# A change to a kernel

A Trainium2 kernel in Tile. Each change is traced through the code before it is run; then its result is given, and at the end why.

## The inputs

From the reference program:

~~~python
D_MODEL = 1024
BATCH = 1
SEQ = 256
DEPTH = 2
N_EVEN = (DEPTH + 1) // 2
N_ODD = DEPTH // 2
D_PLE = 256
EPS = 1e-6
CONV_GROUPS = 8
CONV_GROUP_DIM = 64
CONV_DIM = CONV_GROUPS * CONV_GROUP_DIM
CONV_WIDTH = 3
GMLP_HEADS = 8
GMLP_HEAD_DIM = 64
GMLP_DIM = GMLP_HEADS * GMLP_HEAD_DIM
GMLP_CHUNK = 128
EVEN_IN = 3 * CONV_DIM + 2 * GMLP_DIM
EVEN_MIX = CONV_DIM + GMLP_DIM
MLA_HEADS = 8
MLA_NOPE = 64
MLA_ROPE = 32
MLA_V = 64
MLA_QK = MLA_NOPE + MLA_ROPE
Q_LORA = 384
KV_LORA = 256
ROPE_THETA = 10000.0
ATTN_BLOCK = 128
MLSTM_HEADS = 4
MLSTM_QK = 64
MLSTM_V = 128
MLSTM_CHUNK = 64
ODD_IN = Q_LORA + KV_LORA + MLA_ROPE + 2 * MLSTM_HEADS * MLSTM_QK + 2 * MLSTM_HEADS * MLSTM_V + 2 * MLSTM_HEADS
ODD_MIX = MLA_HEADS * MLA_V + MLSTM_HEADS * MLSTM_V
D_FF = -(-8 * D_MODEL // (3 * 256)) * 256
DEPTH_2 = 1
N_MIXERS = 4
CONV_WIDTH_2 = 31
HGRN_EXPAND = 128
HGRN_HEADS = D_MODEL // HGRN_EXPAND
HGRN_CHUNK = 64
POOL_WINDOWS = (2, 4, 8, 16)
SB_HEADS = 16
def setup_inputs(seed=0):
    out = dict(first_inputs(seed))
    for name, value in second_inputs(seed + 1).items():
        if name != "x":
            out[name + "_2"] = value
    return out
def setup_inputs(seed=0):
    import zlib
    import numpy as np
    out = dict(_drawn_inputs(seed))
    spreads = {}
    factors = {'g_ple': 4.353,
     'ev_g_v': 3.758,
     'od_g_qa': 8.0,
     'od_g_kva': 8.0,
     'od_g_q': 8.0,
     'od_g_k': 8.0,
     'od_g_mh': 4.839,
     'ada_b_2': 5.266,
     'norm_mix_g_2': 8.0,
     'norm_ffn_g_2': 5.127,
     'conv_b_in_2': 8.0,
     'conv_b_dw_2': 8.0,
     'conv_ln_g_2': 8.0,
     'conv_ln_b_2': 8.0,
     'moe_b_rg_2': 8.0,
     'moe_b_re_2': 22.256}
    for name, (base, spread) in spreads.items():
        noise = np.random.default_rng([zlib.crc32(name.encode()), seed]).standard_normal(out[name].shape)
        drawn = base * np.exp(spread * noise) if base else spread * noise
        out[name] = __import__('jax').numpy.asarray(drawn.astype(out[name].dtype))
    for name, factor in factors.items():
        out[name] = (out[name] * factor).astype(out[name].dtype)
    return out
~~~

## The kernel

This version passes the check below. Parts that the changes do not touch are left out, as marked.

~~~python
import math
from contextlib import ExitStack
import concourse.bass as bass
import concourse.tile as tile
from concourse import mybir
from concourse._compat import with_exitstack
F32 = mybir.dt.float32
F32R = mybir.dt.float32r
BF16 = mybir.dt.bfloat16
I32 = mybir.dt.int32
AF = mybir.ActivationFunctionType
ALU = mybir.AluOpType
# ... lines 13 to 15 left out
D = 1024
DFF = 2816
EPS = 1e-6
NEG = -1e30
NEXP = 32
def row_bcast(ap, n, parts=128):
    return bass.AP(tensor=ap.tensor, offset=ap.offset, ap=[[0, parts], [1, n]])
@with_exitstack
def kernel_body(ctx, tc, A, out, stop=None):
    nc = tc.nc
    V, S, T, G, SP = nc.vector, nc.scalar, nc.tensor, nc.gpsimd, nc.sync
    ctx.enter_context(tc.manual_schedule())
    const = ctx.enter_context(tc.tile_pool(name="const", bufs=1))
    small = ctx.enter_context(tc.tile_pool(name="small", bufs=2))
# ... lines 30 to 36 stand in the diff
    def psum(tag):
        return ps.tile([128, 512], F32, name=tag, tag=tag, bufs={"mm": 4, "tp": 2, "aux": 2}[tag])
    def act(o, i, f, scale=1.0, bias=0.0, accum_out=None):
        if accum_out is None:
            return S.activation(o, i, f, bias=bias, scale=scale)
        return S.activation(o, i, f, bias=bias, scale=scale, accum_out=accum_out)
    def tt(o, a, b, op, e=None):
        return (e or V).tensor_tensor(o, a, b, op=op)
    def ts(o, a, s1, s2, op0, op1=None, e=None):
        if op1 is None:
            return (e or V).tensor_scalar(o, a, s1, None, op0=op0)
        return (e or V).tensor_scalar(o, a, s1, s2, op0=op0, op1=op1)
    def stt(o, a, s, b, op0, op1, accum_out=None):
        if accum_out is None:
            return V.scalar_tensor_tensor(o, a, s, b, op0=op0, op1=op1)
        return V.scalar_tensor_tensor(o, a, s, b, op0=op0, op1=op1, accum_out=accum_out)
# ... lines 53 to 58 stand in the diff
    pumping = [False]
    def pump(force=False):
        if pumping[0]:
            return
        pumping[0] = True
        while fills and (force or fills[0][0] <= count[0]):
            fills.pop(0)[1]()
        pumping[0] = False
    def fill(gap, fn):
        due = max(count[0], last_due[0]) + gap
        last_due[0] = due
        fills.append((due, fn))
    def flush():
        pump(force=True)
        last_due[0] = count[0]
    def mm(o, lhsT, rhs, start, stop_):
# ... lines 75 to 118 stand in the diff
    ident = const.tile([128, 128], F32, name="ident")
    G.memset(ident, 1.0)
    G.affine_select(out=ident, in_=ident, pattern=[[1, 128]], compare_op=ALU.is_equal, fill=0.0,
                    base=0, channel_multiplier=-1)
    mhalf = const.tile([128, 32], F32, name="mhalf")
    G.memset(mhalf, -0.5)
    upper = const.tile([128, 128], F32, name="upper")
    G.memset(upper, 1.0)
    G.affine_select(out=upper, in_=upper, pattern=[[1, 128]], compare_op=ALU.is_ge, fill=0.0,
                    base=0, channel_multiplier=-1)
    supper = const.tile([128, 128], F32, name="supper")
    G.memset(supper, 1.0)
    G.affine_select(out=supper, in_=supper, pattern=[[1, 128]], compare_op=ALU.is_gt, fill=0.0,
                    base=0, channel_multiplier=-1)
    cmask = const.tile([128, 256], F32, name="cmask")
    G.memset(cmask, 0.0)
    G.affine_select(out=cmask[:, 128:], in_=cmask[:, 128:], pattern=[[-1, 128]], compare_op=ALU.is_ge,
                    fill=NEG, base=0, channel_multiplier=1)
    ones = const.tile([128, 128], F32, name="ones")
    G.memset(ones, 1.0)
    col, ncol = col_plan()
    vc = const.tile([128, ncol], F32, name="vc")
    S.dma_start(vc, A["cols"])
    pos_i = const.tile([128, 2], I32, name="pos_i")
    S.dma_start(pos_i, A["pos"])
    rowp, nrow = row_plan()
    rows = const.tile([128, nrow], F32, name="rows")
    G.dma_start(rows, row_bcast(A["rows"], nrow))
# ... lines 147 to 150 left out
    l0 = ws_stack.enter_context(tc.tile_pool(name="l0", bufs=1))
# ... lines 152 to 154 left out
    def t512(name, pool, bufs=2):
# ... lines 156 to 160 left out
    G.dma_start(wsT, A["wsT"])
    gv_row = l0.tile([128, 512], F32, name="gv_row")
    G.dma_start(gv_row, row_bcast(A["g_v"], 512))
    ada_row = dram.tile([1, 6 * D], F32, name="ada_row")
    rstd = [None, None]
    junk = const.tile([128, D], BF16, name="junk")
    def power(o, i, n):
        G.tensor_tensor(o, i, mhalf[:, :n], op=ALU.pow)
    def norm_stat(h, want_half=False):
        ss = small.tile([128, 1], F32, name="ss", tag=f"ss{h}")
        act(junk, X[:, h, :], AF.Square, accum_out=ss)
        ms = small.tile([128, 1], F32, name="ms", tag=f"ms{h}")
        ts(ms, ss, 1.0 / D, EPS, MUL, ADD)
# ... lines 174 to 180 stand in the diff
            k = 4 * g + i
            act(dst[:, i, :], src[:, i, :], AF.Identity, scale=sc[:, k:k + 1],
                bias=0.0 if bi is None else bi[:, k:k + 1])
    def x_split(h, g, gcol, src, bi=None):
        xf = small.tile([128, 4, 128], F32, name="xf", tag="xf")
        affine(xf, src, g, vc[:, gcol:gcol + 8] if isinstance(gcol, int) else gcol, bi)
        sl = slice(4 * g, 4 * g + 4)
        V.tensor_copy(xTh[:, h, sl, :], xf)
        tt(xTl[:, h, sl, :], xf, xTh[:, h, sl, :].bitcast(F32), SUB)
    def x_transpose(h, g, gcol):
        tp = psum("tp").rearrange("p (k t) -> p k t", k=4)
        for i in range(4):
            k = 4 * g + i
            T.transpose(tp[:, i, :], X[:, h, k * 128:(k + 1) * 128], ident)
# ... lines 195 to 217 stand in the diff
        if by_half:
            blocks = [nxt(), nxt()]
            for h in range(2):
                pt = psum("mm")
                half_chunk(pt, n, h, blocks)
                evac(h, pt[:, :n])
            return
        pts = [psum("mm"), psum("mm")]
        for bi in range(2):
            b = nxt()
            for h in range(2):
                half_chunk(pts[h], n, h, [b], k0s=(4 * bi,), first=bi == 0, last=bi == 1)
                if bi == 1:
                    evac(h, pts[h][:, :n])
    def split_t(dst_hi, dst_lo, tp):
        act(dst_hi, tp, AF.Copy)
        tt(dst_lo, tp, dst_hi.bitcast(F32), SUB)
    def resid(h, n, pt):
        sl = X[:, h, n * 512:(n + 1) * 512]
        tt(sl, sl, pt, ADD)
    def x0_split(h, g):
        SP.dma_start(x0T[h, g], A["xT"][:, h, 4 * g:4 * g + 4, :])
        gcol = col["g_mix"] + 4 * g
        xf = small.tile([128, 4, 128], F32, name="xf", tag="xf")
        for i in range(4):
            ts(xf[:, i, :], x0T[h, g][:, i, :], vc[:, gcol + i:gcol + i + 1], None, MUL)
        sl = slice(4 * g, 4 * g + 4)
# ... lines 245 to 254 stand in the diff
        norm_stat(h)
    cact = const.tile([128, 8], F32, name="cact")
    def rope_tables():
        lp = small
        posf = lp.tile([128, 2], F32, name="posf", bufs=1)
        V.tensor_copy(posf, pos_i)
        invf = lp.tile([128, 16], F32, name="invf", bufs=1)
        for j in range(16):
            V.memset(invf[:, j:j + 1], float(bass_f32(10000.0 ** (-2.0 * j / 32))))
        ang = lp.tile([128, 2, 16], F32, name="ang", bufs=1)
        for h in range(2):
            ts(ang[:, h, :], invf, posf[:, h:h + 1], None, MUL)
        for q, shift in enumerate((0.25, 0.0)):
            kk = lp.tile([128, 2, 16], F32, name="kk", bufs=1, tag=f"kk{q}")
            ts(kk, ang, 1.0 / (2 * math.pi), shift, MUL, ADD)
            ts(kk, kk, 12582912.0, -12582912.0, ADD, ADD)
            rr = lp.tile([128, 2, 16], F32, name="rr", bufs=1, tag=f"rr{q}")
            stt(rr, kk, -6.28125, ang, MUL, ADD)
            c2 = float(bass_f32(2 * math.pi - 6.28125, 12))
            stt(rr, kk, -c2, rr, MUL, ADD)
            stt(rr, kk, -(2 * math.pi - 6.28125 - c2), rr, MUL, ADD)
            if q == 0:
                ts(rr, rr, math.pi / 2, None, ADD)
            ts(rr, rr, 3.1415925, -3.1415925, MIN, MAX)
            act(kk, rr, AF.Sin)
            for h in range(2):
                for w_, gn in enumerate((row("gq_pe"), row("gk_pe"))):
                    V_dst = rope[:, h, w_, q]
                    if q == 0:
                        tt(V_dst, gn.rearrange("p (a f) -> p a f", a=2),
                           kk[:, h:h + 1, :].to_broadcast([128, 2, 16]), MUL)
                    else:
                        stt(V_dst[:, 0:1, :], gn[:, 16:32].rearrange("p (a f) -> p a f", a=1), -1.0,
                            kk[:, h:h + 1, :], MUL, MUL)
                        tt(V_dst[:, 1:2, :], gn[:, 0:16].rearrange("p (a f) -> p a f", a=1),
                           kk[:, h:h + 1, :], MUL)
    rope = const.tile([128, 2, 2, 2, 2, 16], F32, name="rope")
    gqk = const.tile([96, 1], F32, name="gqk")
# ... lines 293 to 331 stand in the diff
            ada_steps.append((j, half))
    mx = l0
    vn = [None, None]
    gu = [None, None]
    cs = [None, None]
    zc = [None, None]
    bs = [None, None]
    zcT = mx.tile([128, 4, 258], F32, name="zcT")
    V.memset(zcT[:, :, 0:2], 0.0)
    cv = mx.tile([128, 4, 256], F32, name="cv")
    def ev_v(h, pt):
        v_ = t512("gv", mx)
        act(v_, pt, AF.Gelu_apprx_tanh, scale=rstd[h][:, 0:1])
# ... lines 345 to 348 left out
        ts(st, st, 1.0 / 64, EPS, MUL, ADD)
# ... lines 350 to 354 left out
    def ev_u(h, pt):
        u_ = t512("gu", mx)
        act(u_, pt, AF.Gelu_apprx_tanh, scale=rstd[h][:, 0:1])
        gu[h] = u_
    yb = [None, None]
    def spatial(h):
        pt = psum("aux")
# ... lines 362 to 371 left out
    def y_transpose(h, src, k0):
        t_ = psum("tp").rearrange("p (k t) -> p k t", k=4)
        for i in range(4):
            T.transpose(t_[:, i, :], src[:, i * 128:(i + 1) * 128], ident)
        split_t(yTh[:, h, k0:k0 + 4, :], yTl[:, h, k0:k0 + 4, :], t_)
    def ev_c(h, pt):
        cs[h] = t512("cs", mx)
        act(cs[h], pt, AF.Identity, scale=rstd[h][:, 0:1])
    def ev_x(h, pt):
        zc[h] = cs[h]
        stt(zc[h], pt, rstd[h][:, 0:1], cs[h], MUL, MUL)
        def tr():
            t_ = psum("tp").rearrange("p (k t) -> p k t", k=4)
            for i in range(4):
                T.transpose(t_[:, i, :], zc[h][:, i * 128:(i + 1) * 128], ident)
            act(zcT[:, :, 2 + 128 * h:130 + 128 * h], t_, AF.Copy)
            if h == 1:
                c0 = col["ev_w_conv"]
                for k in range(4):
                    ts(cv[:, k, :], zcT[:, k, 0:256], vc[:, c0 + k:c0 + k + 1], None, MUL)
                    for j in (1, 2):
                        stt(cv[:, k, :], zcT[:, k, j:j + 256], vc[:, c0 + 4 * j + k:c0 + 4 * j + k + 1],
                            cv[:, k, :], MUL, ADD)
        fill(8, tr)
    def ev_b(h, pt):
        bs[h] = t512("bs", mx)
        act(bs[h], pt, AF.Identity, scale=rstd[h][:, 0:1])
        def tr():
            t_ = psum("tp").rearrange("p (k t) -> p k t", k=4)
            for i in range(4):
                T.transpose(t_[:, i, :], bs[h][:, i * 128:(i + 1) * 128], ident)
            ya = cv[:, :, 128 * h:128 * h + 128]
            tt(ya, t_, ya, MUL)
            act(yTh[:, h, 0:4, :], ya, AF.Copy)
            tt(yTl[:, h, 0:4, :], ya, yTh[:, h, 0:4, :].bitcast(F32), SUB)
        fill(6, tr)
    dense(512, ev_v)
    dense(512, ev_u)
    for h in range(2):
        fill(12, lambda h=h: spatial(h))
    for h in range(2):
        fill(12, lambda h=h: y_transpose(h, yb[h], 4))
    dense(512, ev_c)
    dense(512, ev_x)
    dense(512, ev_b)
    def yw(h, k):
        return yTh[:, h, k, :], yTl[:, h, k, :]
    def out_proj(korder, gcol, yw, want_half=False):
        pts = {}
        for n in range(2):
            b = nxt()
            for h in range(2):
                pts[n, h] = psum("mm")
                half_chunk(pts[n, h], 512, h, [b], x_of=yw, k0s=(korder[0],), nks=(4,), last=False)
        b2 = [nxt(), nxt()]
        flush()
        for h in range(2):
            for n in range(2):
                half_chunk(pts[n, h], 512, h, [b2[n]], x_of=yw, k0s=(korder[1],), nks=(4,), first=False)
                resid(h, n, pts[n, h])
            boundary(h, gcol, want_half)
    out_proj((4, 0), col["g_ffn"], yw)
    def ffn_ple(l, end, mid=None):
        fs = ExitStack()
        ap_ = fs.enter_context(tc.tile_pool(name=f"ffn{l}", bufs=1, reuse_waits="tile"))
# ... lines 437 to 439 left out
        def a_transpose(h, src, k0, nk):
            t_ = psum("tp").rearrange("p (k t) -> p k t", k=4)
            for i in range(nk):
                T.transpose(t_[:, i, :], src[:, i * 128:(i + 1) * 128], ident)
            split_t(aTh[:, h, k0:k0 + nk, :], aTl[:, h, k0:k0 + nk, :], t_[:, :nk, :])
        def ev_gate(h, pt):
            n = pt.shape[1]
            at[h] = t512("at", ap_, 3)
            act(at[h][:, :n], pt, AF.Silu, scale=rstd[h][:, 0:1])
        def ev_up(j, h, pt):
            n = pt.shape[1]
            a_ = at[h]
            stt(a_[:, :n], pt, rstd[h][:, 0:1], a_[:, :n], MUL, MUL)
            fill(8, lambda: a_transpose(h, a_, 4 * j, n // 128))
        for j in range(FULL):
# ... lines 455 to 461 stand in the diff
            ev_up(FULL, h, pt[:, 256:512])
        dense(512, ev_both)
        pT = ap_.tile([128, 2, 2, 128], F32, name="pT", tag="at", bufs=3)
        SP.dma_start(pT, A["pT"][:, l])
        pTh = ap_.tile([128, 2, 2, 128], F32R, name="pTh", tag="at", bufs=3)
        pTl = ap_.tile([128, 2, 2, 128], F32R, name="pTl", tag="at", bufs=3)
        fill(24, lambda: split_t(pTh, pTl, pT))
        def aw(h, k):
            return aTh[:, h, k, :], aTl[:, h, k, :]
        gcol = col["g_ple"] + 8 * l
        for n in range(2):
            pts = [psum("mm"), psum("mm")]
            for bi in range(4):
                b = nxt()
                for h in range(2):
                    half_chunk(pts[h], 512, h, [b], x_of=aw, k0s=(DOWN_K[bi][0],), nks=(DOWN_K[bi][1],),
                               first=bi == 0, last=False)
            b2 = [nxt(), nxt()]
            for h in range(2):
                half_chunk(pts[h], 512, h, b2, x_of=aw, k0s=(DOWN_K[4][0], DOWN_K[5][0]), nks=(4, 4),
                           first=False)
                resid(h, n, pts[h])
                if n == 1:
                    boundary(h, gcol, want_half=True)
        ppt = ap_.tile([128, 2, D], F32, name="pp", tag="aTl")
        pp = [ppt[:, h, :] for h in range(2)]
        b = nxt()
        if mid is not None:
            mid()
        for n in range(2):
            for h in range(2):
# ... lines 493 to 511 stand in the diff
        for h in range(2):
            SP.dma_start(out[0, h * 128:(h + 1) * 128, :], X[:, h, :])
        ps_stack.close()
        dense_stack.close()
    ws_stack.close()
    if stop == "mix0":
        return dump()
    ffn_ple(0, lambda h: boundary(h, col["g_mix"] + 8, want_half=True))
    if stop == "ple0":
        return dump()
    def mixer1():
        mst = ExitStack()
        mp = mst.enter_context(tc.tile_pool(name="l1", bufs=1, reuse_waits="tile"))
        gmh = mp.tile([128, 512], F32, name="gmh")
        G.dma_start(gmh, row_bcast(A["g_mh"], 512))
# ... lines 527 to 534 left out
        za, ql, kp, mqk, kn, vv, qs, kk, mv, mo = ([None, None] for _ in range(10))
# ... lines 536 to 541 left out
        def sumsq(o, i, n):
            j_ = small.tile([128, 384], BF16, name="junk1", tag="junk1", bufs=1)
            stt(j_[:, :n], i, 1.0, i, MUL, MUL, accum_out=o)
        def lat_t(h, src, n, gcol, dh, dl):
            t_ = psum("tp").rearrange("p (k t) -> p k t", k=4)
            for i in range(n):
                T.transpose(t_[:, i, :], src[:, i * 128:(i + 1) * 128], ident)
            xf = small.tile([128, 4, 128], F32, name="xf", tag="xf")
            for i in range(n):
                act(xf[:, i, :], t_[:, i, :], AF.Identity, scale=vc[:, gcol + i:gcol + i + 1])
            V.tensor_copy(dh, xf[:, :n, :])
            tt(dl, xf[:, :n, :], dh.bitcast(F32), SUB)
        def ev_a(h, pt):
            za[h] = b2(f"za{h}")
            act(za[h][:, :296], pt, AF.Identity, scale=rstd[h][:, 0:1])
# ... lines 557 to 562 left out
            fill(8, lambda: lat_t(h, za[h], 2, col["od_g_kva"], kvh[:, h], kvl[:, h]))
        def rope_apply(o, src, w_, h, nh):
            def b(q, i=None):
                t_ = rope[:, h, w_, q]
                if i is None:
                    return t_.rearrange("p a f -> p (a f)")[:, None, :].to_broadcast([128, nh, 32])
                return t_[:, i:i + 1, :].to_broadcast([128, nh, 16])
            m_ = small.tile([128, 8, 32], F32, name="ropem", tag="ropem", bufs=1)
            tt(m_[:, :nh, 0:16], src[:, :, 16:32], b(1, 0), MUL)
            tt(m_[:, :nh, 16:32], src[:, :, 0:16], b(1, 1), MUL)
            tt(o, src, b(0), MUL)
            tt(o, o, m_[:, :nh, :], ADD)
        def ev_b(h, pt):
            ql[h] = b2(f"ql{h}")
            act(ql[h][:, :384], pt, AF.Identity, scale=rstd[h][:, 0:1])
            sumsq(stat[h][:, 2:3], ql[h][:, 0:384], 384)
            for j, n in enumerate((256, 32, 384)):
                ts(stat[h][:, j:j + 1], stat[h][:, j:j + 1], 1.0 / n, EPS, MUL, ADD)
# ... lines 581 to 583 left out
            ts(kp_[:, 0, :], za[h][:, 256:288], rq[h][:, 1:2], None, MUL)
            kp[h] = small.tile([128, 1, 32], F32, name="kp", tag=f"kp{h}", bufs=1)
            rope_apply(kp[h], kp_, 1, h, 1)
            fill(8, lambda: lat_t(h, ql[h], 3, col["od_g_qa"], qlh[h], qll[h]))
            if h == 1:
                gates()
        W = [None, None]
        mstat = {}
        def gates():
            f = gz[:, :, 4:8]
            af = small.tile([128, 2, 4], F32, name="af", bufs=1)
            ts(af, f, -1.0, None, MUL)
            tt(af, af, f, MAX)
            act(af, af, AF.Exp, scale=-1.0)
            ts(af, af, 1.0, None, ADD)
            act(af, af, AF.Ln)
            lf = small.tile([128, 2, 4], F32, name="lf", bufs=1)
            stt(lf, f, 0.0, af, MIN, SUB)
            fill(8, lambda: gates2(lf))
            for h in range(2):
                fill(10, lambda h=h: arow(h))
        def gates2(lf):
            pt = psum("aux")
            T.matmul(pt[:, 0:4], upper, lf[:, 0, :], start=True, stop=True)
            T.matmul(pt[:, 4:8], upper, lf[:, 1, :], start=True, stop=False)
            T.matmul(pt[:, 4:8], ones, lf[:, 0, :], start=False, stop=True)
            F_ = small.tile([128, 2, 4], F32, name="Fcum", bufs=1)
            V.tensor_copy(F_, pt[:, 0:8].rearrange("p (h a) -> p h a", h=2))
            a_ = small.tile([128, 2, 4], F32, name="a_", bufs=1)
            tt(a_, gz[:, :, 0:4], F_, SUB)
            mstat["F"], mstat["a"] = F_, a_
        def arow(h):
            t_ = psum("tp").rearrange("p (k t) -> p k t", k=4)
            for i in range(4):
                T.transpose(t_[:, i, :], mstat["a"][:, h, i:i + 1].to_broadcast([128, 128]), ident)
            cm = cmask[:, 128:256][:, None, :]
            if h == 0:
                W[0] = [b2("w0a", (128, 2, 128)), b2("w0b", (128, 2, 128))]
                W[1] = [b2("w1a", (128, 2, 256)), b2("w1b", (128, 2, 256))]
                for j in range(2):
                    tt(W[0][j], t_[:, 2 * j:2 * j + 2, :], cm.to_broadcast([128, 2, 128]), ADD)
                    V.tensor_copy(W[1][j][:, :, 0:128], t_[:, 2 * j:2 * j + 2, :])
# ... lines 626 to 629 left out
            for j, w_ in enumerate(W[h]):
                red(M_[:, 2 * j:2 * j + 2], w_, MAX)
            ts(M_, M_, 0.0, None, MAX)
            em = small.tile([128, 4], F32, name="em", tag=f"em{h}", bufs=1)
            tt(em, M_, mstat["F"][:, h, :], ADD)
            ts(M_, M_, -1.0, None, MUL)
            act(em, em, AF.Exp, scale=-1.0)
            mstat["em", h] = em
            for i in range(4):
                w_ = W[h][i // 2][:, i % 2, :]
                act(w_, w_, AF.Exp, bias=M_[:, i:i + 1])
        def ev_c(h, pt):
            mqk[h] = b2(f"mqk{h}")
            act(mqk[h], pt, AF.Identity, scale=rstd[h][:, 0:1])
            def tr():
                t_ = psum("tp").rearrange("p (k t) -> p k t", k=4)
                for i in range(4):
                    T.transpose(t_[:, i, :], mqk[h][:, i * 128:(i + 1) * 128], ident)
                act(mT[:, :, h * 128:(h + 1) * 128], t_, AF.Copy)
            fill(8, tr)
        def norm8(src, n, name):
            sq = b2("sq8", (128, 8, n))
            tt(sq, src, src, MUL)
            st = small.tile([128, 8], F32, name="st8", tag="st8" + name)
            red(st, sq, ADD)
            ts(st, st, 1.0 / n, EPS, MUL, ADD)
# ... lines 656 to 658 left out
        def head_t(h, src, g, dst, scale=None):
            t_ = psum("tp").rearrange("p (k t) -> p k t", k=4)
            for i in range(4):
                T.transpose(t_[0:96, i, :], src[:, 4 * g + i, :], ident)
            if scale is None:
                act(dst, t_[0:96], AF.Copy)
            else:
                act(dst, t_[0:96], AF.Identity, scale=scale)
        def do_k(h):
            r8 = norm8(kn[h], 64, f"k{h}")
            kk[h] = b3(f"kk{h}")
            tt(kk[h][:, :, 0:64], kn[h], r8, MUL)
            V.tensor_copy(kk[h][:, :, 64:96], kp[h].to_broadcast([128, 8, 32]))
            for g in range(2):
                fill(8 - 4 * g, lambda g=g: head_t(h, kk[h], g, kT[:, 4 * g:4 * g + 4, h * 128:(h + 1) * 128]))
        def do_q(h):
# ... lines 675 to 679 left out
            qr = b2("qr", (128, 8, 32))
            rope_apply(qr, qp, 0, h, 8)
            V.tensor_copy(qp, qr)
            for g in range(2):
                fill(8 - 4 * g, lambda g=g: head_t(h, qs[h], g, qT[h][:, 4 * g:4 * g + 4, :], gqk))
        def ev_v(h, pt):
            mv[h] = b2(f"mv{h}")
            act(mv[h], pt, AF.Identity, scale=rstd[h][:, 0:1])
# ... lines 688 to 694 stand in the diff
        for h in range(2):
            kn[h], vv[h] = b2(f"kn{h}", (128, 8, 64)), b2(f"vv{h}", (128, 8, 64))
            for n in range(2):
# ... lines 698 to 704 stand in the diff
            do_k(h)
        b = [nxt(), nxt()]
        for h in range(2):
            qs[h] = b3(f"qs{h}")
            for n in range(2):
                pt = psum("mm")
                half_chunk(pt, 384, h, [b[n]], x_of=lambda h, k: (qlh[h][:, k, :], qll[h][:, k, :]),
                           k0s=(0,), nks=(3,))
                act(qs[h][:, 4 * n:4 * n + 4, :], pt[:, :384].rearrange("p (a d) -> p a d", a=4),
                    AF.Identity, scale=rq[h][:, 2:3])
# ... lines 715 to 719 left out
        def s1(g):
            h, hd, n = banks[g]
            w_ = 128 * (h + 1)
            pt = psum("aux").rearrange("p (a k) -> p a k", a=n)
            for i in range(n):
                T.matmul(pt[:, i, :], qT[h][:, hd + i, :], kT[:, hd + i, 0:w_], start=True, stop=True)
            P[g] = b2("P", (128, n, w_))
            m_ = cmask[:, 256 - w_:256] if h else cmask[:, 128:256]
            stt(P[g], pt, qk_scale, m_[:, None, :].to_broadcast([128, n, w_]), MUL, ADD)
            mx_ = small.tile([128, 4], F32, name="mx_", tag="mx_")
            red(mx_[:, :n], P[g], MAX)
            ts(mx_[:, :n], mx_[:, :n], -1.0, None, MUL)
# ... lines 732 to 734 left out
        def s2(g):
            t_ = psum("tp").rearrange("p (k t) -> p k t", k=4)
            pf = P[g].rearrange("p a k -> p (a k)")
            for i in range(4):
                T.transpose(t_[:, i, :], pf[:, i * 128:(i + 1) * 128], ident)
            PT[g] = b2("PT", (128, 4, 128))
            act(PT[g], t_, AF.Copy)
        def s3(g):
            h, hd, n = banks[g]
            if hd == 0:
                pvt[h] = psum("mm")
            nk = h + 1
            for i in range(n):
                for k in range(nk):
                    T.matmul(pvt[h][:, (hd + i) * 64:(hd + i + 1) * 64], PT[g][:, i * nk + k, :],
                             vv[k][:, hd + i, :], start=k == 0, stop=k == nk - 1)
        def s4(h):
            V.reciprocal(rsum[h], rsum[h])
# ... lines 753 to 755 left out
        def y_tr(h, src, k0):
            t_ = psum("tp").rearrange("p (k t) -> p k t", k=4)
            for i in range(4):
                T.transpose(t_[:, i, :], src[:, i * 128:(i + 1) * 128], ident)
            split_t(xTh[:, h, k0:k0 + 4, :], xTl[:, h, k0:k0 + 4, :], t_)
        mbanks = [(0, 0), (0, 1), (1, 0), (1, 1)]
        den = [small.tile([128, 4], F32, name="den", tag=f"den{h}", bufs=1) for h in range(2)]
        def m1(g):
            h, s_ = mbanks[g]
            w_ = 128 * (h + 1)
            pt = psum("aux")[:, :2 * w_].rearrange("p (a k) -> p a k", a=2)
            for a in range(2):
                T.matmul(pt[:, a, :], mT[64 * s_:64 * s_ + 64, a, h * 128:(h + 1) * 128],
                         mT[64 * s_:64 * s_ + 64, 2 + a, 0:w_], start=True, stop=True)
            wt = W[h][s_]
            stt(wt, pt, 64 ** -0.5, wt, MUL, MUL)
            red(den[h][:, 2 * s_:2 * s_ + 2], wt, ADD)
            sw[g] = wt
        def m2(g):
            h, s_ = mbanks[g]
            n = 2 * (h + 1)
            t_ = psum("tp").rearrange("p (k t) -> p k t", k=4)
            sf = sw[g].rearrange("p a k -> p (a k)")
            for i in range(n):
                T.transpose(t_[:, i, :], sf[:, i * 128:(i + 1) * 128], ident)
            swT[g] = b2("swT", (128, n, 128))
            act(swT[g], t_[:, :n, :], AF.Copy)
        def m3(g):
            h, s_ = mbanks[g]
            if s_ == 0:
                pvt["m", h] = psum("mm")
            nk = h + 1
            for a in range(2):
                hd = 2 * a + s_
                for k in range(nk):
                    T.matmul(pvt["m", h][:, hd * 128:(hd + 1) * 128], swT[g][:, a * nk + k, :],
                             mv[k][:, hd * 128:(hd + 1) * 128], start=k == 0, stop=k == nk - 1)
        def m4(h):
            d_ = den[h]
            nd = small.tile([128, 4], F32, name="nd", tag="nd")
            ts(nd, d_, -1.0, None, MUL)
            tt(nd, nd, d_, MAX)
            tt(nd, nd, mstat["em", h], MAX)
            V.reciprocal(nd, nd)
            hm = b2("hm", (128, 4, 128))
            for a in range(2):
                tt(hm[:, 2 * a:2 * a + 2, :], pvt["m", h][:, 256 * a:256 * a + 256].rearrange("p (s d) -> p s d", s=2),
                   nd.rearrange("p (s a) -> p a s", s=2)[:, a, :][:, :, None].to_broadcast([128, 2, 128]), MUL)
            sq = b2("sqm", (128, 4, 128))
            tt(sq, hm, hm, MUL)
            st = small.tile([128, 4], F32, name="stm", tag="stm")
            red(st, sq, ADD)
# ... lines 808 to 821 stand in the diff
        steps += [(m1, 0), (s2, 0), (m1, 1), (s2, 1), (s3, 0), (m2, 0), (s1, 2), (s3, 1), (m2, 1), (s1, 3),
                  (s2, 2), (s4, 0), (m1, 2), (s1, 4), (s2, 3), (s3, 2), (m3, 0), (m1, 3), (s1, 5), (m3, 1),
                  (s2, 4), (s3, 3), (m2, 2), (m4, 0), (s2, 5), (s3, 4), (m3, 2), (m2, 3), (s3, 5), (s4, 1),
                  (m3, 3), (m4, 1)]
        for f, g in steps:
            fill(4, lambda f=f, g=g: f(g))
        dense(512, ev_v)
        dense(512, ev_o)
# ... lines 830 to 832 left out
        for h in range(2):
            m5(h)
            fill(6, lambda h=h: y_tr(h, mstat["y", h], 4))
# ... lines 836 to 841 left out
    def conv_boundary(h):
        norm_stat(h)
        conv_in[h] = diag_rstd(h)
        if h == 0:
            fill(16, lambda: conv_x(0, 0))
            fill(4, lambda: conv_x(0, 1))
    def conv_x(h, g):
        tp = psum("tp").rearrange("p (k t) -> p k t", k=4)
        x_scaled_t(tp, h, g, conv_in[h])
        x_split(h, g, conv_g, tp, bi=modc[:, 0:8])
    conv_g = const.tile([128, 8], F32, name="conv_g")
    moe_g = const.tile([128, 8], F32, name="moe_g")
    def mod_gains():
        c0, c1 = col["norm_mix_g_2"], col["norm_ffn_g_2"]
        stt(conv_g, modc[:, 8:16], 1.0, vc[:, c0:c0 + 8], ADD, MUL)
        stt(moe_g, modc[:, 32:40], 1.0, vc[:, c1:c1 + 8], ADD, MUL)
# ... lines 858 to 861 left out
    cp = cstk.enter_context(tc.tile_pool(name="conv", bufs=1, reuse_waits="tile"))
    yc = cp.tile([128, 8, 256], F32, name="yc")
    g1row = cp.tile([128, D], F32, name="g1row")
    G.dma_start(g1row, row_bcast(ada_row[0:1, 2 * D:3 * D], D))
    wcv = cp.tile([128, 256], F32, name="wcv")
    G.dma_start(wcv, A["w_conv"])
    wsh = wcv.rearrange("p (m n) -> p m n", m=8)
    onesd = cp.tile([128, 128], F32, name="onesd")
    G.memset(onesd, 1.0 / D)
    mu = psum("aux")
    eye = cp.tile([128, 32], F32, name="eye")
    red(eye, ident.rearrange("p (j c) -> p c j", j=4), ADD)
    UW = 288
    def conv_mm(pt, w, c0, h):
        if h is None:
            o, hs = pt.rearrange("p (h t) -> p h t", h=2), slice(0, 2)
# ... lines 878 to 885 stand in the diff
        tt(taps[m], wsh[:, m, :, None].to_broadcast([128, 32, 32]),
           eye[:, None, :].to_broadcast([128, 32, 32]), MUL, e=G)
    def conv_u(m, pt):
        cb = col["conv_b_in_2"]
        sg = cp.tile([128, 256], F32, name="sg", tag="sg", bufs=2)
        act(sg, pt[:, 256:512], AF.Sigmoid, bias=vc[:, cb + 8 + m:cb + 9 + m])
        q, i = divmod(m, 2)
        if i == 0:
            upair[q] = cp.tile([128, 2, UW], F32, name="u", tag="u", bufs=2)
            G.memset(upair[q][:, :, 0:30], 0.0)
            G.memset(upair[q][:, :, 286:UW], 0.0)
        u = upair[q]
        stt(u[:, i, 30:286], pt[:, 0:256], vc[:, cb + m:cb + m + 1], sg, ADD, MUL)
# ... lines 899 to 901 left out
        G.dma_start(ud.rearrange("m c s -> c m s"), u)
        u4[q] = cp.tile([128, 8, 284], F32, name="u4", tag="u4", bufs=2)
        for j in range(4):
            G.dma_start(u4[q][32 * j:32 * j + 32],
                        bass.AP(tensor=ud.tensor, offset=ud.offset + j,
                                ap=[[UW, 32], [32 * UW, 8], [1, 284]]))
    def conv_pe(m):
        pt = psum("mm")
# ... lines 910 to 913 left out
        c0 = col["conv_b_dw_2"]
        act(yc[:, m, :], pt[:, 0:256], AF.Identity, bias=vc[:, c0 + m:c0 + m + 1])
# ... lines 916 to 918 left out
    p01 = [psum("mm"), psum("mm")]
# ... lines 920 to 929 left out
    def conv_in_proj(m):
        w = nxt()
        pt = psum("mm")
# ... lines 933 to 948 left out
    ss_c = psum("aux")
    sq = [None, None]
    for q in range(2):
        ms = slice(4 * q, 4 * q + 4)
        tt(yc[:, ms, :], yc[:, ms, :], mu[:, None, 0:256].to_broadcast([128, 4, 256]), SUB)
        sq[q] = cp.tile([128, 4, 256], F32, name="sq", tag="u4", bufs=2)
        act(sq[q], yc[:, ms, :], AF.Square)
    for h in range(2):
        for m in range(8):
            T.matmul(ss_c[:, h:h + 1], sq[m // 4][:, m % 4, h * 128:(h + 1) * 128], ones[:, 0:1],
                     start=m == 0, stop=m == 7)
    lv = small.tile([128, 2], F32, name="lv", bufs=1)
    ts(lv, ss_c[:, 0:2], 1.0 / D, EPS, MUL, ADD)
    lr = small.tile([128, 2], F32, name="lr", bufs=1)
    power(lr, lv, 2)
    rb = psum("tp")
    for h in range(2):
        T.transpose(rb[:, h * 128:(h + 1) * 128], lr[:, h:h + 1].to_broadcast([128, 128]), ident)
    cg, cb = col["conv_ln_g_2"], col["conv_ln_b_2"]
    for m in range(8):
        y = yc[:, m, :]
        tt(y, y, rb[:, 0:256], MUL)
        act(y, y, AF.Silu, scale=vc[:, cg + m:cg + m + 1], bias=vc[:, cb + m:cb + m + 1])
        y2 = y.rearrange("p (h t) -> p h t", h=2)
        act(xTh[:, :, m, :], y2, AF.Copy)
        tt(xTl[:, :, m, :], y2, xTh[:, :, m, :].bitcast(F32), SUB)
    moe_dg = [None, None]
    for n in range(2):
        def ev_co(h, pt, n=n):
# ... lines 978 to 980 left out
            if n == 1:
                norm_stat(h)
                moe_dg[h] = diag_rstd(h)
        dense(512, ev_co, by_half=n == 1)
# ... lines 985 to 987 left out
    dense_stack.close()
    ps_stack.close()
    moe = ctx.enter_context(tc.tile_pool(name="moe", bufs=1, reuse_waits="tile"))
    wring = ctx.enter_context(tc.tile_pool(name="wring", bufs=10, side="right", reuse_waits="tile"))
    psm = ctx.enter_context(tc.tile_pool(name="psm", bufs=1, space=PSUM))
    def pbank(tag):
        return psm.tile([128, 512], F32, name=tag, tag=tag, bufs={"acc": 4, "gu": 2, "w": 2}[tag])
    wcount = [0]
    def wload(e, b):
        q = wcount[0] % 14
        wcount[0] += 1
        if q < 4:
            t_ = ring.tile([128, 2048], F32, name="raw", tag="raw")
        else:
            t_ = wring.tile([128, 2048], F32, name="wr", tag="wr")
        SP.dma_start(t_, A["moe"][e, b])
        return t_
    g2row = moe.tile([128, D], F32, name="g2row")
    ACTQ = G
    ACTQ.dma_start(g2row, row_bcast(ada_row[0:1, 5 * D:6 * D], D))
    frow = moe.tile([128, D], F32, name="frow")
    ACTQ.dma_start(frow, row_bcast(A["final_g"], D))
    rtp = ExitStack()
    rt = rtp.enter_context(tc.tile_pool(name="route", bufs=1, reuse_waits="tile"))
# ... lines 1012 to 1014 left out
    for h in range(2):
        h2T = moe.tile([128, 8, 128], F32, name="h2T", tag="ye", bufs=2)
        for g in range(2):
            tp = pbank("w").rearrange("p (k t) -> p k t", k=4)
            x_scaled_t(tp, h, g, moe_dg[h])
            affine(h2T[:, 4 * g:4 * g + 4, :], tp, g, moe_g, modc[:, 24:32])
# ... lines 1021 to 1027 left out
    G.iota(iota_i, pattern=[[1, 64]], base=0, channel_multiplier=0)
    iota64 = rtile("iota64", 64, pool=moe)
    V.tensor_copy(iota64, iota_i)
    iom = rtile("iom", 32)
    ts(iom, iota64[:, 0:32], -64.0, None, ADD)
# ... lines 1033 to 1046 left out
    tt(eg, lg[:, :, 0:4], vg[:, :, None].to_broadcast([128, 2, 4]), SUB)
# ... lines 1048 to 1054 left out
    ts(on, og, -1.0, -NEG, ADD, MUL)
# ... lines 1056 to 1058 left out
    stt(em2, o1, 2 * NEG, em2, MUL, ADD)
    o2, v2 = first_of(em2, 32, "2")
    p2_ = rtile("p2_", 2)
    tt(p2_, v2, v1, SUB)
    act(p2_, p2_, AF.Exp)
    p1_ = rtile("p1_", 2)
    ts(p1_, p2_, 1.0, None, ADD)
    tt(p1_, p1_, sg_, MUL)
    V.reciprocal(p1_, p1_)
# ... lines 1068 to 1077 left out
    T.matmul(rp[:, 32:64], ones, asg[:, 0, :], start=False, stop=True)
    T.matmul(rp[:, 64:96], ones, asg[:, 0, :], start=True, stop=False)
    T.matmul(rp[:, 64:96], ones, asg[:, 1, :], start=False, stop=True)
    rank = rtile("rank", 2, 32, pool=moe)
    ts(rank, rp[:, 0:64].rearrange("p (h e) -> p h e", h=2), 1.0, None, ADD)
    tt(rank, rank, asg, MUL)
    ts(rank, rank, -1.0, None, ADD)
    more = rtile("more", 32, pool=moe)
    cnt = rtile("cnt", 32)
    V.tensor_copy(cnt, rp[:, 64:96])
    ts(more, cnt, 64.0, None, ALU.is_gt)
    for lim in (128.0, 192.0):
        stt(more, cnt, lim, more, ALU.is_gt, ADD)
    upto = rtile("upto", 32, pool=moe)
    V.tensor_tensor_scan(upto, ones[:, 0:32], more, 0.0, op0=MUL, op1=ADD)
    before = rtile("before", 32, pool=moe)
    tt(before, upto, more, SUB)
    nblk = moe.tile([1, 1], I32, name="nblk")
    V.tensor_copy(nblk, upto[0:1, 31:32])
# ... lines 1097 to 1138 left out
        py = [pbank("w"), pbank("w")]
# ... lines 1140 to 1152 left out
    acc = {(h, c): pbank("acc") for h in range(2) for c in range(2)}
# ... lines 1154 to 1212 left out
        t_ = moe.tile([128, 512], F32, name="mo_t", tag="hid", bufs=2)
# ... lines 1214 to 1232 left out
        for c0, n in spans:
# ... lines 1234 to 1239 left out
        for k0, nk in K8:
# ... lines 1241 to 1248 left out
    for k0, nk in K8:
# ... lines 1250 to 1276 left out
def lay_out(I):
# ... lines 1278 to 1280 left out
    dense = np.zeros((len(plan), 128, 2048), f4)
    for i, (nk, parts) in enumerate(plan):
# ... lines 1283 to 1337 left out
~~~

## The check

Each version is built for the chip and then run in the instruction-level simulator with its race detector on. The run must end, and the outputs must be finite and agree with the reference within bounds. A version can fail by a data race, a semaphore race, a deadlock, NaN or inf, wrong values, a read of memory that it has not written, or a refusal by the build. The simulator fills memory that was never written with NaN and refuses most reads of bytes that still belong to an earlier tile. Tile gives a tile its slot at its first write; tiles of one tag take their slots in the order in which the code first writes them, while other ready work may be reordered; a deadlock over slots is found when the kernel is built.

## Change 1, to the kernel above

~~~diff
--- before.py
+++ after.py
@@ -30,7 +30,7 @@
     xp = ctx.enter_context(tc.tile_pool(name="xp", bufs=1))
     ring = ctx.enter_context(tc.tile_pool(name="ring", bufs=4))
     dense_stack = ExitStack()
-    split = dense_stack.enter_context(tc.tile_pool(name="split", bufs=4, side="right"))
+    split = dense_stack.enter_context(tc.tile_pool(name="split", bufs=8, side="right"))
     dram = ctx.enter_context(tc.tile_pool(name="scratch", bufs=1, space=DRAM))
     ps_stack = ExitStack()
     ps = ps_stack.enter_context(tc.tile_pool(name="ps", bufs=1, space=PSUM))
@@ -53,6 +53,7 @@
     def red(o, i, op):
         return V.tensor_reduce(o, i, op=op, axis=AX.X)
     MUL, ADD, SUB, MAX, MIN = ALU.mult, ALU.add, ALU.subtract, ALU.max, ALU.min
+    BG_EVERY = 12
     count = [0]
     last_due = [0]
     fills = []
@@ -75,44 +76,62 @@
         T.matmul(o, lhsT, rhs, start=start, stop=stop_)
         if not pumping[0]:
             count[0] += 1
+            if background and count[0] >= quiet[0] and count[0] % BG_EVERY == 0:
+                background.pop(0)()
             pump()
     def mm3(o, x, w, start, stop_):
         mm(o, x[0], w[0], start, False)
         mm(o, x[0], w[1], False, False)
         mm(o, x[1], w[0], False, stop_)
     seq = [(nk, sum(p_[4] for p_ in parts)) for nk, parts in weight_plan()]
-    ADA_FROM = 16
-    LOOK = 2
-    done = {}
-    pos = [0, 0]
+    ADA_FROM = 20
+    halves = []
+    first_half = []
+    for i, (nk, n) in enumerate(seq):
+        first_half.append(len(halves))
+        per = {512: 2, 296: 2, 384: 2, 1024: 1, 256: 4}[n]
+        halves += [(i, k0, min(per, nk - k0)) for k0 in range(0, nk, per)]
+    AHEAD = 4
+    raws, ready = {}, {}
+    at_ = [0, 0]
+    quiet = [0]
+    background = []
+    ada_raw = {}
     ada_steps = []
-    def prep(pieces=1, between=()):
-        i = pos[0]
-        pos[0] += 1
-        nk, n = seq[i]
+    def prep(between=None):
+        j = at_[0]
+        at_[0] += 1
+        i, k0, nk = halves[j]
+        n = seq[i][1]
+        if k0 == 0:
+            raws[0] = ring.tile([128, 2048], F32, name="raw", tag="raw")
+            pieces = 2 if between else 1
+            f = seq[i][0] * n
+            for q in range(pieces):
+                c = slice(q * f // pieces, (q + 1) * f // pieces)
+                SP.dma_start(raws[0][:, c], A["dense"][i, :, c])
+            if i >= ADA_FROM and (i - ADA_FROM) * 2 % 7 < 2 and ada_steps:
+                ada_load(*ada_steps.pop(0))
+        hi = split.tile([128, 1024], F32R, name="hi", tag="hi")
+        lo = split.tile([128, 1024], F32R, name="lo", tag="lo")
         f = nk * n
-        raw = ring.tile([128, 2048], F32, name="raw", tag="raw")
-        hi = split.tile([128, 2048], F32R, name="hi", tag="hi")
-        lo = split.tile([128, 2048], F32R, name="lo", tag="lo")
-        for j in range(pieces):
-            c = slice(j * f // pieces, (j + 1) * f // pieces)
-            SP.dma_start(raw[:, c], A["dense"][i, :, c])
-            act(hi[:, c], raw[:, c], AF.Copy)
-            tt(lo[:, c], raw[:, c], hi[:, c].bitcast(F32), SUB)
-            if j < len(between):
-                between[j]()
-        done[i] = tuple(t[:, :f].rearrange("p (k n) -> p k n", n=n) for t in (hi, lo))
-        if i >= ADA_FROM and (i - ADA_FROM) * 2 % 7 < 2:
-            if ada_raw:
-                ada_step(*next(iter(ada_raw)))
-            if ada_steps:
-                ada_load(*ada_steps.pop(0))
+        src = raws[0][:, k0 * n:k0 * n + f]
+        act(hi[:, :f], src, AF.Copy)
+        tt(lo[:, :f], src, hi[:, :f].bitcast(F32), SUB)
+        for k in range(nk):
+            ready[i, k0 + k] = j, hi[:, k * n:(k + 1) * n], lo[:, k * n:(k + 1) * n]
+    def need(i, k):
+        while (i, k) not in ready:
+            prep()
+        j, hi, lo = ready[i, k]
+        if count[0] >= quiet[0]:
+            while at_[0] <= min(j + AHEAD, len(halves) - 1):
+                prep()
+        return hi, lo
     def nxt():
-        i = pos[1]
-        pos[1] += 1
-        while pos[0] <= min(i + LOOK, len(seq) - 1):
-            prep()
-        return done.pop(i)
+        i = at_[1]
+        at_[1] += 1
+        return lambda k: need(i, k)
     X = xp.tile([128, 2, D], F32, name="X")
     xTh = xp.tile([128, 2, 8, 128], F32R, name="xTh")
     xTl = xp.tile([128, 2, 8, 128], F32R, name="xTl")
@@ -174,7 +193,7 @@
         rs = small.tile([128, 2], F32, name="rs", tag=f"rs{h}")
         power(rs[:, 0:1], ms, 1)
         if want_half:
-            ts(rs[:, 1:2], rs[:, 0:1], 0.5, None, MUL)
+            tt(rs[:, 1:2], rs[:, 0:1], mhalf[:, 0:1], MUL, e=G)
         rstd[h] = rs
     def affine(dst, src, g, sc, bi=None):
         for i in range(4):
@@ -195,23 +214,26 @@
         x_split(h, g, gcol, tp)
     def diag_rstd(h):
         dg = small.tile([128, 128], F32, name="dg", tag=f"dg{h}", bufs=1)
-        ts(dg, ident, rstd[h][:, 0:1], None, MUL)
+        ts(dg, ident, rstd[h][:, 0:1], None, MUL, e=G)
         return dg
     def x_scaled_t(tp, h, g, dg):
         for i in range(4):
             k = 4 * g + i
             T.matmul(tp[:, i, :], X[:, h, k * 128:(k + 1) * 128], dg, start=True, stop=True)
-    def boundary(h, gcol, want_half=False, gap=10):
-        norm_stat(h, want_half)
-        last_due[0] = max(last_due[0], count[0])
+    QUIET = 30
+    def boundary(h, gcol, want_half=False, gap=8):
+        quiet[0] = count[0] + QUIET
+        last_due[0] = count[0]
         fill(gap, lambda: x_transpose(h, 0, gcol))
-        fill(4, lambda: x_transpose(h, 1, gcol))
+        fill(3, lambda: x_transpose(h, 1, gcol))
+        fill(2, lambda: norm_stat(h, want_half))
     def xw(h, k):
         return xTh[:, h, k, :], xTl[:, h, k, :]
     def half_chunk(pt, n, h, blocks, x_of=xw, k0s=(0, 4), nks=(4, 4), first=True, last=True):
-        for bi, (hi, lo) in enumerate(blocks):
+        for bi, w in enumerate(blocks):
             for kk in range(nks[bi]):
-                mm3(pt[:, :n], x_of(h, k0s[bi] + kk), (hi[:, kk, :n], lo[:, kk, :n]),
+                hi, lo = w(kk)
+                mm3(pt[:, :n], x_of(h, k0s[bi] + kk), (hi[:, :n], lo[:, :n]),
                     first and bi == 0 and kk == 0,
                     last and bi == len(blocks) - 1 and kk == nks[bi] - 1)
     def dense(n, evac, by_half=False):
@@ -245,10 +267,13 @@
         V.tensor_copy(xTh[:, h, sl, :], xf)
         tt(xTl[:, h, sl, :], xf, xTh[:, h, sl, :].bitcast(F32), SUB)
     x0_split(0, 0)
-    prep(4, (lambda: None, lambda: x0_split(1, 0)))
+    prep(True)
+    x0_split(1, 0)
+    prep()
     x0_split(0, 1)
     x0_split(1, 1)
-    prep(2)
+    prep()
+    prep()
     for h in range(2):
         SP.dma_start(X[:, h, :], A["x"][0, h * 128:(h + 1) * 128, :])
     for h in range(2):
@@ -293,39 +318,36 @@
     tt(gqk, vc[0:96, col["g_q"]:col["g_q"] + 1], vc[0:96, col["g_k"]:col["g_k"] + 1], MUL)
     tt(wsT, wsT, upper[:, None, :].to_broadcast([128, 8, 128]), MUL)
     ada_acc = {}
-    ada_raw = {}
     def ada_load(j, half):
         raw = ring.tile([128, 2048], F32, name="raw", tag="raw")
-        ada_raw[j, half] = raw.rearrange("p (k n) -> p k n", n=512)
+        rv = raw.rearrange("p (k n) -> p k n", n=512)
         SP.dma_start(raw, A["ada"][2 * j + half])
-    def ada_step(j, half):
-        rv = ada_raw.pop((j, half))
-        if half == 0:
+        for kk in range(4):
+            background.append(lambda kk=kk: ada_mac(j, 4 * half + kk, rv[:, kk, :]))
+    def ada_mac(j, k, w_):
+        if k == 0:
             ada_acc[j] = small.tile([128, 512], F32, name="ada_acc", tag="ada_acc", bufs=1)
-        acc = ada_acc[j]
-        for kk in range(4):
-            k = 4 * half + kk
-            if k == 0:
-                ts(acc, rv[:, 0, :], cact[:, 0:1], None, MUL)
-            else:
-                stt(acc, rv[:, kk, :], cact[:, k:k + 1], acc, MUL, ADD)
-        if half == 1:
+            ts(ada_acc[j], w_, cact[:, 0:1], None, MUL)
+        else:
+            stt(ada_acc[j], w_, cact[:, k:k + 1], ada_acc[j], MUL, ADD)
+        if k == 7:
             br = small.tile([1, 512], F32, name="ada_b", tag="ada_b", bufs=1)
             G.dma_start(br, A["ada_b"][0:1, 512 * j:512 * (j + 1)])
-            def finish():
-                pt = psum("aux")
-                T.matmul(pt[0:1, :], ones[:, 0:1], acc, start=True, stop=True)
-                tt(br, pt[0:1, :], br, ADD)
-                if j // 2 in (2, 5):
-                    G.dma_start(ada_row[0:1, 512 * j:512 * (j + 1)], br)
-                else:
-                    fill(12, columns)
-            def columns():
-                pt = psum("aux")
-                for i in range(4):
-                    T.matmul(pt[:, i:i + 1], br[0:1, i * 128:(i + 1) * 128], ones[0:1, 0:1], start=True, stop=True)
-                V.tensor_copy(modc[:, 4 * j:4 * j + 4], pt[:, 0:4])
-            fill(40, finish)
+            background.insert(0, lambda: None)
+            background.insert(1, lambda: ada_sum(j, br))
+    def ada_sum(j, br):
+        pt = psum("aux")
+        T.matmul(pt[0:1, :], ones[:, 0:1], ada_acc[j], start=True, stop=True)
+        tt(br, pt[0:1, :], br, ADD)
+        if j // 2 in (2, 5):
+            G.dma_start(ada_row[0:1, 512 * j:512 * (j + 1)], br)
+        else:
+            background.insert(0, lambda: ada_columns(j, br))
+    def ada_columns(j, br):
+        pt = psum("aux")
+        for i in range(4):
+            T.matmul(pt[:, i:i + 1], br[0:1, i * 128:(i + 1) * 128], ones[0:1, 0:1], start=True, stop=True)
+        V.tensor_copy(modc[:, 4 * j:4 * j + 4], pt[:, 0:4])
     modc = const.tile([128, 48], F32, name="modc")
     for j in range(12):
         for half in range(2):
@@ -455,7 +477,7 @@
             if l == 0 and j == 1:
                 act(cact, vc[:, col["c"]:col["c"] + 8], AF.Silu)
                 rope_tables()
-            dense(512, ev_gate)
+            dense(512, ev_gate, by_half=j == 0)
             dense(512, lambda h, pt, j=j: ev_up(j, h, pt))
         def ev_both(h, pt):
             ev_gate(h, pt[:, 0:256])
@@ -493,19 +515,19 @@
                 pt = psum("mm")
                 for kk in range(2):
                     mm3(pt, (pTh[:, h, kk, :], pTl[:, h, kk, :]),
-                        tuple(t_[:, kk, n * 512:(n + 1) * 512] for t_ in b), kk == 0, kk == 1)
-                act(pp[h][:, n * 512:(n + 1) * 512], pt, AF.Copy, scale=0.5)
+                        tuple(t_[:, n * 512:(n + 1) * 512] for t_ in b(kk)), kk == 0, kk == 1)
+                act(pp[h][:, n * 512:(n + 1) * 512], pt, AF.Copy, scale=-0.5)
         flush()
         for n in range(2):
             def ev_ple(h, pt, n=n):
                 tg = t512("at", ap_, 3)
                 act(tg, pt, AF.Tanh, scale=rstd[h][:, 1:2])
-                stt(tg, tg, 1.0, pp[h][:, n * 512:(n + 1) * 512], ADD, MUL)
+                stt(tg, tg, -1.0, pp[h][:, n * 512:(n + 1) * 512], ADD, MUL)
                 sl = X[:, h, n * 512:(n + 1) * 512]
                 tt(sl, sl, tg, ADD)
                 if n == 1:
                     end(h)
-            dense(512, ev_ple, by_half=n == 1)
+            dense(512, ev_ple, by_half=True)
         fs.close()
     def dump():
         flush()
@@ -688,7 +710,7 @@
         def ev_o(h, pt):
             mo[h] = b2(f"mo{h}")
             act(mo[h], pt, AF.Tanh, scale=rstd[h][:, 1:2])
-        dense(296, ev_a)
+        dense(296, ev_a, by_half=True)
         dense(384, ev_b)
         dense(512, ev_c)
         b = nxt()
@@ -698,7 +720,7 @@
                 pt = psum("mm")
                 for k in range(2):
                     mm3(pt, (kvh[:, h, k, :], kvl[:, h, k, :]),
-                        tuple(t_[:, k, n * 512:(n + 1) * 512] for t_ in b), k == 0, k == 1)
+                        tuple(t_[:, n * 512:(n + 1) * 512] for t_ in b(k)), k == 0, k == 1)
                 pv = pt.rearrange("p (a d) -> p a d", a=4)
                 act(kn[h][:, 4 * n:4 * n + 4, :], pv[:, :, 0:64], AF.Identity, scale=rq[h][:, 0:1])
                 act(vv[h][:, 4 * n:4 * n + 4, :], pv[:, :, 64:128], AF.Identity, scale=rq[h][:, 0:1])
@@ -808,14 +830,14 @@
             ts(st, st, 1.0 / 128, EPS, MUL, ADD)
             r4 = small.tile([128, 4], F32, name="r4", tag="r4")
             power(r4, st, 4)
-            ts(r4, r4, 0.5, None, MUL)
+            ts(r4, r4, -0.5, None, MUL)
             tt(hm, hm, r4[:, :, None].to_broadcast([128, 4, 128]), MUL)
             hf = hm.rearrange("p a d -> p (a d)")
             tt(hf, hf, gmh, MUL)
             mstat["y", h] = hf
         def m5(h):
             hf = mstat["y", h]
-            stt(hf, mo[h], 1.0, hf, ADD, MUL)
+            stt(hf, mo[h], -1.0, hf, ADD, MUL)
         steps = []
         for g in range(2):
             steps += [(s1, g)]
@@ -878,8 +900,9 @@
         else:
             o, hs = pt[:, h * 128:(h + 1) * 128], h
         for k in range(8):
+            wk = w(k)
             for i, (w_, x_) in enumerate(((0, xTh), (0, xTl), (1, xTh))):
-                mm(o, w[w_][:, k, c0:c0 + 128], x_[:, hs, k, :], k == 0 and i == 0, k == 7 and i == 2)
+                mm(o, wk[w_][:, c0:c0 + 128], x_[:, hs, k, :], k == 0 and i == 0, k == 7 and i == 2)
     u4, taps, upair = {}, {}, {}
     def conv_taps_w(m):
         taps[m] = cp.tile([128, 32, 32], F32, name="taps", tag="taps", bufs=4)
~~~

### Trace

1. Diff in order.
 - `split` goes to `bufs=8`.
 - `mm` pops `background` on every 12th count past `quiet`.
 - `prep` splits half blocks into `hi`/`lo` of 1024 columns; `need` fetches lazily; `nxt` returns a lookup. ADA loads start at block 20.
 - `want_half` and `diag_rstd` move to G.
 - `boundary` sets `quiet` and defers `norm_stat` into a fill.
 - `half_chunk` calls `w(kk)`.
 - The startup preps change.
 - ADA steps become single `ada_mac` pops, then `ada_sum` and `ada_columns` (PSUM `aux`, tags `ada_acc`, `ada_b`).
 - Gate j=0, both PLE passes and `ev_a` become `by_half`.
 - Signs flip in the tanh paths.
 - `conv_mm` uses `w(k)`.

2. Space and shapes. `split` held 2 tags x 4 x 8192 B = 65536 B per partition; now 2 x 8 x 4096 B = 65536 B. The pieces are 2x512, 2x296=592, 2x384=768, 1x1024 and 4x256, all at most 1024. For q, nk=3 gives pieces of 2 and 1 through `min(per, nk - k0)`. `raws[0][:, k0 * n:k0 * n + f]` matches the k-major layout of the old rearrange. The printed uses name only those five widths.

3. Can a half be overwritten before its last reader? `need` on half j preps through j+4. In a `by_half` dense the four halves j0..j0+3 are reread for h=1. The largest prep during h=0 is j0+7, so eight are live in eight slots, and j0+8 is asked for only at j0+4, in the next dense. `out_proj` and the last down pair also hold four halves. The PLE and kv blocks hold two, reaching j0+5. The q pair holds four. The conv lines 920 to 929 are left out; `p01` has two banks, and two 256-wide blocks would also be four halves.

4. Startup: `prep(True)` loads block 0 in two DMAs and splits half 0; the next `prep()` splits half 1, and the last two cover block 1. Every `raws[0]` read follows its DMA, and the ADA raw is a separate tile, so `raws[0]` survives `ada_load`.

5. Counts, needed for fills and pops. Only `mm` outside pumping counts. A full 512 block is 24, so block 36 starts at 24 x 36 = 864. Down is 3x24+12+48=132 per n: 996, then 1128. The PLE projection ends at 1152, the PLE gates at 1200 and 1248. Mixer 1 runs to 1644, FFN 1 down starts at 2172 and ends at 2436.

6. Are `xTh` and `rstd` ready now that `norm_stat` is deferred? After PLE, `end(0)` comes at 1224: fills due 1232, 1235, 1237. `end(1)` at 1248: 1256, 1259, 1261. `ev_a` is `by_half`: h=0 mms start at 1248 and evacuate at 1272; h=1 mms start at 1272. All are emitted earlier. The same spacing holds after `out_proj`, where `flush()` has emptied the queue and gate j=0 is `by_half`. After down, boundaries fall at 1104 and 1128, and the later `flush()` precedes `ev_ple`. `x_transpose(0)` overwrites only `xTh[:, 0]`, whose reads were already emitted.

7. Does the lazy ADA queue strand `ring`? Loads fall at blocks 20, 24, 27, 31, and so on. Block 48 loads at count 1080, and pops stop after 1104 until 1164. At 1164, `need` for block 50 preps block 52 while some macs of ADA 48 are unemitted. Counting raw 49, 50, 51, 52, raw 52 is the fourth later tile. With strict rotation V would meet `lo` of block 52 before the macs that free its slot, a deadlock.

8. That rotation assumption is wrong. The old `prep(20)` split raw 20 before `ada_step` read the ADA tile of block 16, with raw 17, 18, 19 and 20 between, and four buffers; it would have deadlocked too. Slots come from the free pool, and raw 49 is already consumed. The real limit is four live tiles. At 1164 these are ADA 48, raw 52 and ADA 52: three.

9. The queue elsewhere. ADA 52's macs finish by about 1296. ADA 55 loads at 1278, when the queue reopens, with at most ADA 52 still live. ADA 59 loads at 1344, after which 55's macs end near 1368. ADA 69's last mac falls at 1680, just before ADA 73 loads. Never more than two ADA raws and one dense raw are live. Supply is 14 pops per 7 blocks against 10 or 11 used, with four lost at each boundary.

10. Completion. Block 87 supplies j=9, whose columns pop near 2088, before PLE of FFN 1; `mod_gains` needs j up to 9. Its call line is left out. Block 101 supplies j=11, summed near 2400, before `g2row`. The queue is therefore empty before `mu` and `ss_c` hold `aux`. `cact` is emitted before gate 1 (count 432), and the first mac pops at 444.

11. `ada_acc` and `ada_b` have one buffer. `background.insert` places the sum and columns before the next j's k=0, so old readers are emitted before the next first write. `ada_sum` takes an `aux` bank and evacuates it at once; its matmul inside another open group is in a different bank, so no accumulation bits are cleared there.

12. Signs. `mhalf` is -0.5, so `rs[:,1:2]` is -0.5 rstd and tanh yields -t. PLE: (-t-1)(-0.5p) = 0.5(1+t)p. mLSTM: (-t-1) times a gain of -0.5 is the same. All printed users of column 1 are flipped.

13. G operands are SBUF: `rs`, `mhalf`, `ident`, `dg`. The Trainium skill bars GpSimd only from PSUM here. It does not say whether the build takes `tensor_scalar` with a pointer scalar on G; that is a small remaining risk.

14. Weighing. No fault stands. The riskiest new access is `ring` reuse with delayed macs; it closes on the live count at the block-52 prep, since `background.pop(0)()` keeps at most two ADA raws outstanding. The forecast is a pass, with doubt left for the unseen conv lines and slot behaviour at build.

Verdict before the run: it passes the check (chance of passing: 77 in 100).

### Result

The version passed the check.

## Why change 1 passed

A near version read memory that it had not written, or went out of bounds:

~~~text
RuntimeError: Attempt to read data for sbuf tensor cact_186 (id: 47) accessed memory that's uninitialized
~~~

From that version to this one:

~~~diff
--- before.py
+++ after.py
@@ -85,5 +85,5 @@
         mm(o, x[1], w[0], False, stop_)
     seq = [(nk, sum(p_[4] for p_ in parts)) for nk, parts in weight_plan()]
-    ADA_FROM = 16
+    ADA_FROM = 20
     halves = []
     first_half = []
~~~

Nothing may read `cact` before `act(cact, vc[:, col["c"]:col["c"] + 8], AF.Silu)`, which the code issues at `l == 0 and j == 1`, after 432 counted matmuls. Each `ada_mac` reads `cact`, and pops depend only on the matmul count and the queue. `ADA_FROM = 20` keeps the order: the first half of block 20 is half 40, and the last `need` of up j=0 is half 35, which prepares only to 39. Half 40 is prepared at gate j=1, half 36, after the `act`; the first pop is at 444.

With `ADA_FROM = 16`, block 16 (half 32) loads during gate j=0. The quiet window of `out_proj` ends at 336+30=366, where `need` on half 29 prepares to half 33. The first pop is then at 372, and `ts(ada_acc[j], w_, cact[:, 0:1], None, MUL)` reads `cact` 60 counts before its write. The message names `cact_186` as uninitialized; the differing line is only that constant.

The older kernel also had 16, but loaded there and ran `ada_step` at the next firing, block 20, prepared by `nxt` of block 18, after the write. Running macs from the queue removed that delay. The deciding rule, that memory is written before it is read, is the check's and the message's.

On a chip. No chip run of this version is shown, and a pass in the simulator leaves that open.

The trace in hindsight. No step that the verdict rests on is false; step 1 says that both PLE passes become `by_half`, but the pass at `n == 1` already was, and only the one at `n == 0` is new. Step 10 decided it: "`cact` is emitted before gate 1 (count 432), and the first mac pops at 444". Both numbers recount, but the step omits why block 20 is not prepared sooner (39 against 40), the margin the near version lost; step 14 ranks ring reuse as riskiest instead. Step 7's deadlock holds only under strict rotation, and step 8 withdraws it rightly. The counts 1080, 1164, 1296, 1344, 1680, 2088 and 2400 recount. Step 3's conv blocks and step 10's `mod_gains` call rest on left-out lines, and step 5's 4, 4, 4, 2 split of the down blocks on an unprinted list. The pass settles these for the check, and step 13's doubt about `tensor_scalar` on G.

To carry over. When a change moves work into a queue popped by a counter, find the earliest count at which its first item can pop, and compare that with the count at which each operand's only write is issued.
